# A change to a kernel

A Trainium2 kernel in raw Bass. Each change is traced through the code before it is run; then its result is given, and at the end why.

## The inputs

From the reference program:

~~~python
D_MODEL = 1024
BATCH = 1
SEQ = 128
DEPTH = 1
DEC_BATCH = 1
DEC_SEQ = 512
PAST_LEN = 256
GRID_W = 64
ATT_WIDTH = D_MODEL // 2
CONV_WIDTH = D_MODEL - ATT_WIDTH
HEAD_DIM = 64
N_ATT_HEADS = ATT_WIDTH // HEAD_DIM
CONV_K = 3
WIN_ROWS_MAX = 8
WIN_COLS = 16
COL_BLOCK = 16
KEY_SPAN = COL_BLOCK + WIN_COLS
N_COL_BLOCKS = GRID_W // COL_BLOCK
CTX_Q_BLOCK = 128
N_GROUPS = 4
EXPERTS_PER_GROUP = 4
N_EXPERTS = N_GROUPS * EXPERTS_PER_GROUP
TOP_K = 2
D_EXPERT = D_MODEL // 4
ALPHA = (2 * DEPTH) ** 0.25
BETA = (8 * DEPTH) ** -0.25
LN_EPS = 1e-5
NEG_INF = -1e30
kernel_name = "hybrid_natten_shortconv_hmoe_diffusion_step"
_drawn_inputs = setup_inputs
def setup_inputs(seed: int = 0) -> dict:
    key = jax.random.key(seed)
    ks = jax.random.split(key, 22)
    D = D_MODEL
    mix = ATT_WIDTH + CONV_WIDTH
    def nrm(k, shape, s):
        return s * jax.random.normal(k, shape, jnp.float32)
    return {
        "x_prompt": nrm(ks[0], (BATCH, SEQ, D), 1.0),
        "x_sample": nrm(ks[1], (DEC_BATCH, DEC_SEQ, D), 1.0),
        "cache_k": nrm(ks[2], (DEC_BATCH, DEPTH, N_ATT_HEADS, PAST_LEN, HEAD_DIM), 1.0),
        "cache_v": nrm(ks[3], (DEC_BATCH, DEPTH, N_ATT_HEADS, PAST_LEN, HEAD_DIM), 1.0),
        "c": nrm(ks[4], (DEC_BATCH, D), 1.0),
        "c_ctx": nrm(ks[5], (D,), 1.0),
        "w_ada": nrm(ks[6], (DEPTH, D, 6 * D), 0.5 * D ** -0.5),
        "b_ada": nrm(ks[7], (DEPTH, 6 * D), 0.02),
        "w_in": nrm(ks[8], (DEPTH, D, 3 * ATT_WIDTH + 3 * CONV_WIDTH), D ** -0.5),
        "conv_w": nrm(ks[9], (DEPTH, CONV_K, CONV_WIDTH), CONV_K ** -0.5),
        "rpb": nrm(ks[10], (DEPTH, N_ATT_HEADS, 2 * WIN_ROWS_MAX - 1, 2 * WIN_COLS - 1), 0.1),
        "w_out": nrm(ks[11], (DEPTH, mix, D), BETA * mix ** -0.5),
        "ln1_g": 1.0 + nrm(ks[12], (DEPTH, D), 0.02),
        "ln1_b": nrm(ks[13], (DEPTH, D), 0.02),
        "w_router_group": nrm(ks[14], (DEPTH, D, N_GROUPS), D ** -0.5),
        "b_router_group": nrm(ks[15], (DEPTH, N_GROUPS), 0.01),
        "w_router_expert": nrm(ks[16], (DEPTH, D, N_EXPERTS), D ** -0.5),
        "b_router_expert": nrm(ks[17], (DEPTH, N_EXPERTS), 0.01),
        "w_expert_in": nrm(ks[18], (DEPTH, N_EXPERTS, D, 2 * D_EXPERT), D ** -0.5),
        "w_expert_out": nrm(ks[19], (DEPTH, N_EXPERTS, D_EXPERT, D), BETA * D_EXPERT ** -0.5),
        "ln2_g": 1.0 + nrm(ks[20], (DEPTH, D), 0.02),
        "ln2_b": nrm(ks[21], (DEPTH, D), 0.02),
    }
def setup_inputs(seed=0):
    import zlib
    import numpy as np
    out = dict(_drawn_inputs(seed))
    spreads = {}
    factors = {'cache_k': 8.0,
     'cache_v': 6.845,
     'rpb': 64.0,
     'ln1_g': 2.789,
     'b_router_group': 159.06,
     'b_router_expert': 45.259,
     'ln2_g': 25.804,
     'ln2_b': 23.994,
     'ln1_b': 3.844}
    for name, (base, spread) in spreads.items():
        noise = np.random.default_rng([zlib.crc32(name.encode()), seed]).standard_normal(out[name].shape)
        drawn = base * np.exp(spread * noise) if base else spread * noise
        out[name] = __import__('jax').numpy.asarray(drawn.astype(out[name].dtype))
    for name, factor in factors.items():
        out[name] = (out[name] * factor).astype(out[name].dtype)
    return out
~~~

## The kernel

This version passes the check below. Parts that the changes do not touch are left out, as marked.

~~~python
import concourse.bass as bass
from concourse import mybir
from contextlib import ExitStack
def build(nc, ins, outs):
    fp32 = mybir.dt.float32
    fp32r = mybir.dt.float32r
    i32 = mybir.dt.int32
    ALU = mybir.AluOpType
    ACT = mybir.ActivationFunctionType
    AX = mybir.AxisListType
    NS = ins["x_sample"].shape[1]
    NP = ins["x_prompt"].shape[1]
    D = ins["x_sample"].shape[2]
    TOK = NS + NP
    P = 128
    KD = D // P
    NT = TOK // P
    TS = NS // P
    HEADS, PAST, DH = ins["cache_k"].shape[2:]
    AW = HEADS * DH
    HP = HEADS // 2
    GRID = 64
    ROWS = NS // GRID
    NB, CB, SPAN = 4, 16, 32
# ... lines 25 to 27 left out
    NE = ins["w_expert_in"].shape[1]
    NG = 4
    EG = NE // NG
    DE = ins["w_expert_out"].shape[2]
    CH = 512
# ... lines 33 to 35 left out
    CAP = P
    MORE = (2 * TOK) // CAP
    SLOTS = (NE + MORE) * CAP
    NA = 2 * 6
    RP0 = CB
# ... lines 41 to 52 stand in the diff
    C_CH = C_BACK + P
    C_COL = C_CH + NE + MORE + 1
    C_END = C_COL + P
    ctx = ExitStack()
    with ctx:
        def sb(name, shape, dt=fp32):
            return ctx.enter_context(nc.sbuf_tensor(name, shape, dt))
        def sem(name):
            return ctx.enter_context(nc.semaphore(name))
# ... lines 62 to 67 left out
        uni = sb("uni", [P, 11264])
        cond_r = sb("cond_r", [P, KD, 4], fp32r)
        const = sb("const", [P, C_END])
# ... lines 71 to 84 stand in the diff
        back = const[:, C_BACK:C_BACK + P]
        tri = const[:, C_TRI:C_TRI + P]
        mask3 = const[:, C_MASK:C_MASK + 3 * SPAN].rearrange("p (a k) -> p a k", a=3)
        def dram(name, shape, dt=fp32):
            return nc.dram_tensor(name, shape, dt, kind="Internal").ap()
        def dap(t, offset, pattern):
            return bass.AP(tensor=t.tensor, offset=offset, ap=pattern)
# ... lines 92 to 95 left out
        h2_dram = dram("h2_rows", (TOK, D))
# ... lines 97 to 123 left out
        ln1_g = uni[:, 3 * D:4 * D]
        ln1_b = uni[:, 4 * D:5 * D]
        h2_rows = uni[:, 5200:5200 + 2 * D].rearrange("p (b d) -> p b d", b=2)
# ... lines 127 to 141 stand in the diff
        aT_lo = act_lo[:, 2 * D:2 * D + 4 * P].rearrange("p (b k t) -> p b k t", b=2, k=2)
# ... lines 143 to 203 left out
        s_rpz = sem("rpb_pad_zeroed")
# ... lines 205 to 228 left out
        s_wrl = sem("router_weights_loaded")
# ... lines 230 to 240 left out
        s_h2c = sem("h2_T_ready")
# ... lines 242 to 253 stand in the diff
        s_hgt = sem("rows_transposed_for_expert")
# ... lines 255 to 271 left out
        s_ovg = sem("overflow_rows_gathered")
        s_ovs = sem("overflow_rows_stored")
        s_fv = sem("final_vectors_loaded")
        s_fy = [sem(f"final_rows_gathered_{n}") for n in range(NT)]
        s_fg = sem("first_rows_weighted")
# ... lines 277 to 306 left out
        T_ORDER = [NT - 1] + list(range(NT - 1))
# ... lines 308 to 310 left out
        def _(sp):
# ... lines 312 to 393 left out
            for n, t in enumerate(T_ORDER):
                sp.wait_ge(s_fin[n], 1)
                dst = outs["y_prompt"][0] if t == NT - 1 else outs["y_sample"][0][t * P:(t + 1) * P, :]
                sp.dma_start(dst, x1[:, t, :]).then_inc(s_done, 16)
# ... lines 398 to 400 left out
        def _(pool):
# ... lines 402 to 408 stand in the diff
            pool.dma_start(rp_dram, rp_pad[0:HEADS * DR, :]).then_inc(s_rp, 16)
            pool.wait_ge(s_rp, 32)
            for h in range(HEADS):
                for a in range(3):
                    src = dap(rp_dram, h * DR * RPW + RP0 - CB + 8 * a, [[1, CB], [RPW, DR], [1, SPAN]])
                    pool.dma_start(bias_t[CB * h:CB * h + CB, a, :, :], src).then_inc(s_bt, 16)
            pool.dma_start(ck_nat.rearrange("p a (h d) -> p a h d", h=HEADS)[:, 0],
                           ins["cache_k"][0, 0][:, 0:P, :].rearrange("h t d -> t h d")).then_inc(s_ck, 16)
# ... lines 417 to 425 stand in the diff
            pool.dma_start(bias_dram, bias_t.rearrange("p a r k -> p (a r k)")).then_inc(s_bd, 16)
            pool.wait_ge(s_bd, 16)
            def load_bias(h):
                if h >= 2:
                    pool.wait_ge(s_nm, NB * (h - 1))
                for a in range(3):
                    src = dap(bias_dram, h * CB * 3 * TW + a * TW,
# ... lines 433 to 445 left out
            for n, t in enumerate(T_ORDER):
                pool.wait_ge(s_xn, n + 1)
                nc.gpsimd.tensor_tensor(x1[:, t, :], x1[:, t, :], ln1_g, ALU.mult).then_inc(s_plc, 1)
                pool.wait_ge(s_h2, n + 1)
                pool.dma_start(h2_dram[t * P:(t + 1) * P, :], h2_rows[:, n % 2, :]).then_inc(s_h2s[n % 2], 16)
                pool.wait_ge(s_plc, n + 1)
                nc.gpsimd.tensor_tensor(x1[:, t, :], x1[:, t, :], ln1_b, ALU.add).then_inc(s_x1, 1)
            pool.wait_ge(s_lc, 1)
            pool.wait_ge(s_x1, NT)
# ... lines 455 to 462 stand in the diff
            for c in range(NE + 4):
                if c < NE:
                    if c >= 2:
                        pool.wait_ge(s_hgt, c - 1)
                    gather(c, c % 2, list_s[:, c:c + 1])
                if c >= 4:
# ... lines 469 to 481 stand in the diff
            for b in range(2):
                pool.wait_ge(s_yst[b], 16 * (NE // 2))
# ... lines 484 to 493 stand in the diff
                    pool.wait_ge(s_fv, 64)
                y1 = fin_y[:, n, 0, :]
                nc.gpsimd.tensor_tensor(y1, y1, fin_v[:, cond_of(T_ORDER[n]), :], ALU.mult).then_inc(s_fm, 1)
            def add_shift(n):
                pool.wait_ge(s_fw, n)
                xt = x1[:, T_ORDER[n], :]
                nc.gpsimd.tensor_tensor(xt, xt, fin_v[:, 3, :], ALU.add).then_inc(s_fin[n], 1)
# ... lines 501 to 511 left out
        def _(act):
# ... lines 513 to 663 left out
            def h2_copy(n):
                act.wait_ge(s_h2t, n + 1)
                if n >= 1:
                    act.wait_ge(s_lg, n)
                else:
                    act.wait_ge(s_mlo, HP + 1)
                nc.scalar.activation(h2_T[:, 0:4, :], PS[:, 4, :].rearrange("p (k t) -> p k t", k=4), ACT.Copy)
                nc.scalar.activation(h2_T[:, 4:8, :], PS[:, 5, :].rearrange("p (k t) -> p k t", k=4), ACT.Copy).then_inc(s_h2c, 1)
            def root(n):
                act.wait_ge(s_var, n + 1)
                nc.scalar.activation(std[:, n % 2:n % 2 + 1], mv[:, n % 2, 1:2], ACT.Sqrt, bias=eps).then_inc(s_std, 1)
            def normed(n):
                act.wait_ge(s_nb, n + 1)
                nc.scalar.activation(x1[:, T_ORDER[n], :], ln_t[:, n % 2, :], ACT.Identity, bias=nbias[:, n % 2:n % 2 + 1],
# ... lines 678 to 684 stand in the diff
            def expert_whi(e, h):
                b = e % 2
                if e < 2:
                    act.wait_ge(s_mo, NT)
                else:
                    act.wait_ge(s_hid, e - 1)
                act.wait_ge(s_raw[b][h], 16 * (NCH // 2 + e // 2 + 1))
                half = slice(h * 4 * CH, (h + 1) * 4 * CH)
                nc.scalar.activation(w_hi[:, b, half], raw[:, b, half], ACT.Copy).then_inc((s_whi, s_whp)[h], 1)
# ... lines 694 to 705 left out
            def half_tanh(c, b):
                act.wait_ge(s_hid, c + 1)
                nc.scalar.activation(sil[:, 0, :], PS[:, b, 0:DE], ACT.Tanh, scale=0.5).then_inc(s_ex, 1)
            def act_hi_copy(c, b):
                act.wait_ge(s_at, c + 1)
                nc.scalar.activation(aT_hi[:, b, :, :], PS[:, 4, 0:2 * P].rearrange("p (k t) -> p k t", k=2), ACT.Copy).then_inc(s_ahi, 1)
            def y_copy(c):
                b = c % 2
                act.wait_ge(s_y, c + 1)
# ... lines 715 to 727 stand in the diff
                    y_copy(c - 2)
# ... lines 729 to 742 left out
            with act.If(more > 0):
                act.wait_ge(s_yst[1], 16 * (NE // 2))
                with act.Fori(0, more) as i:
# ... lines 746 to 757 left out
                    nc.scalar.activation(wo_hi, raw_o[:, 1, :].rearrange("p (k n) -> p k n", k=2), ACT.Copy).then_inc(s_ohi, 1)
# ... lines 759 to 762 left out
                    nc.scalar.activation(y_sb[:, 1, :], PS[:, 6:8, :].rearrange("p a n -> p (a n)"), ACT.Copy).then_inc(s_ya, 1)
# ... lines 764 to 770 stand in the diff
            for n in range(NT):
# ... lines 772 to 780 left out
        def _(dve):
            chain = [0]
            def link(ins_):
                chain[0] += 1
                ins_.then_inc(s_dv, 1)
                dve.wait_ge(s_dv, chain[0])
# ... lines 787 to 931 left out
            def inverse(n):
                b = n % 2
                dve.wait_ge(s_std, n + 1)
                link(V.reciprocal(rstd[:, b:b + 1], std[:, b:b + 1]))
            def scaled(dst, src, n, g, b_):
# ... lines 937 to 944 stand in the diff
                    if n == 0:
                        dve.wait_ge(s_cache, 32)
                    link(V.tensor_scalar(lin_a[:, j, :], lin_a[:, j, :], 1.0, None, ALU.add))
# ... lines 948 to 957 left out
                V.tensor_tensor(row, PS[:, b:b + 2, :].rearrange("p a n -> p (a n)"), gate_a[:, j, :], ALU.mult).then_inc(s_mor, 1)
                dve.wait_ge(s_mor, n + 1)
                link(V.scalar_tensor_tensor(out=row, in0=x1[:, t, :], scalar=ALPHA, in1=row, op0=ALU.mult, op1=ALU.add))
                moments(row, n)
                inverse(n)
# ... lines 963 to 968 stand in the diff
                else:
                    dve.wait_ge(s_whp, e + 1)
# ... lines 971 to 1035 stand in the diff
            link(V.tensor_reduce(ov, above, AX.X, ALU.add))
            ends = rt[:, 1180:1180 + NE]
            steps = [ends, rt[:, 30:30 + NE]]
            src = ov
            for i in range(4):
                dst, w = steps[(i + 1) % 2], 1 << i
                V.tensor_copy(dst[:, 0:w], src[:, 0:w])
                link(V.tensor_tensor(dst[:, w:NE], src[:, w:NE], src[:, 0:NE - w], ALU.add))
                src = dst
# ... lines 1045 to 1074 stand in the diff
                                 const[:, C_IOTA:C_IOTA + MORE].unsqueeze(2).to_broadcast([P, MORE, NE]), ALU.is_le))
            link(V.tensor_reduce(over_f[:, 1:1 + MORE], le, AX.X, ALU.add))
# ... lines 1077 to 1084 stand in the diff
                                ALU.subtract).then_inc(s_olo, 1)
            def gathered_lo(c, b):
                dve.wait_ge(s_ghi, c + 1)
                V.tensor_tensor(hgT_lo[:, b, :, :], PS[:, 2:4, :].rearrange("p a (k t) -> p (a k) t", k=4),
                                hgT_hi[:, b, :, :].bitcast(fp32), ALU.subtract).then_inc(s_glo, 1)
            def silu_times_up(c, b):
# ... lines 1091 to 1096 left out
                V.scalar_tensor_tensor(out=sil[:, 2, :], in0=sil[:, 1, :], scalar=0.5, in1=PS[:, b, DE:2 * DE],
                                       op0=ALU.mult, op1=ALU.mult).then_inc(s_sl, 1)
            def act_lo_sub(c, b):
# ... lines 1100 to 1107 stand in the diff
                if c >= 1:
# ... lines 1109 to 1114 left out
                if c + 2 < NE:
# ... lines 1116 to 1121 stand in the diff
                    expert_wlo(i + NE, 1, 0)
                    expert_wlo(i + NE, 1, 1)
# ... lines 1124 to 1126 left out
                    act_lo_sub(i + NE, 1)
# ... lines 1128 to 1134 stand in the diff
                xt = x1[:, T_ORDER[n], :]
                link(V.scalar_tensor_tensor(out=xt, in0=xt, scalar=ALPHA, in1=fin_y[:, n, 0, :], op0=ALU.mult, op1=ALU.add))
# ... lines 1137 to 1158 left out
        def _(pe):
# ... lines 1160 to 1283 left out
            def values(u):
# ... lines 1285 to 1295 left out
                else:
# ... lines 1297 to 1299 left out
                    for j in range(4):
                        h = 2 * j + u - UNITS
                        mm = T.matmul(PS[r:r + DH, 6, j * P:(j + 1) * P], stage[:, 0, h * DH:(h + 1) * DH],
# ... lines 1303 to 1309 left out
            for u in range(NU + 3):
                if u < NU:
                    scores(u)
                if u == 1:
                    for m in range(HP):
                        mm = T.transpose(PS[:, 6, m * P:(m + 1) * P], kT[:, m, NS:TOK], ident)
# ... lines 1316 to 1322 left out
            def mix_out(n):
                t = T_ORDER[n]
                if n >= 2:
                    pe.wait_ge(s_mor, n - 1)
# ... lines 1327 to 1335 stand in the diff
            def turn_h2(n):
                pe.wait_ge(s_h2, n + 1)
                if n >= 1:
                    pe.wait_ge(s_h2c, n)
                for k in range(KD):
# ... lines 1341 to 1370 stand in the diff
                else:
                    pe.wait_ge(s_hg[b], 16 * (c // 2 + 1))
                if not isinstance(c, int) or c >= 1:
                    pe.wait_ge(s_glo, c)
                for k in range(KD):
                    mm = T.transpose(PS[:, 2 + k // 4, (k % 4) * P:(k % 4 + 1) * P], hg[:, b, k * P:(k + 1) * P], ident)
                mm.then_inc(s_hgt, 1)
            def up_half(c, b, h):
# ... lines 1379 to 1386 left out
                for k in range(4 * h, 4 * h + 4):
                    mm = three(PS[:, b, :], hgT_hi[:, b, k, :], hgT_lo[:, b, k, :], wh[:, k, :], wl[:, k, :], k == 0, k == KD - 1)
                if h == 1:
                    mm.then_inc(s_hid, 1)
            def down(c, b):
# ... lines 1392 to 1395 left out
                for h in range(2):
                    for k in range(2):
                        mm = three(PS[:, 6 + h, :], aT_hi[:, b, k, :], aT_lo[:, b, k, :], wo_hi[:, k, h * CH:(h + 1) * CH],
                                   wo_lo[:, k, h * CH:(h + 1) * CH], k == 0, k == 1)
                mm.then_inc(s_y, 1)
            def turn_act(c, b):
                pe.wait_ge(s_sl, 2 * c + 2)
                if not isinstance(c, int) or c >= 1:
                    pe.wait_ge(s_alo, c)
# ... lines 1405 to 1418 stand in the diff
                    turn_rows(c + 1, (c + 1) % 2)
# ... lines 1420 to 1432 left out
def constants():
    import numpy as np
    P, NE, CAP, NT, MORE, SPAN, CB, NS = 128, 16, 128, 5, 10, 32, 16, 8
    ident = np.eye(P, dtype=np.float32)
    tri = np.triu(np.ones((P, P), np.float32), 1)
# ... lines 1438 to 1440 left out
    for kind in range(3):
        key = k + (32, 8, 0)[kind]
        q = c + (48, 16, 0)[kind]
# ... lines 1444 to 1453 stand in the diff
_INS = ["x_prompt", "x_sample", "cache_k", "cache_v", "c", "c_ctx", "w_ada", "b_ada", "w_in", "conv_w", "rpb", "w_out",
        "ln1_g", "ln1_b", "w_router_group", "b_router_group", "w_router_expert", "b_router_expert", "w_expert_in",
# ... lines 1456 to 1458 left out
def kernel(**inputs):
# ... lines 1460 to 1464 left out
    arrays, ins, outs = {}, {}, {}
# ... lines 1466 to 1468 left out
    for name in _INS + ["const"]:
        a = arrays[f"in_{name}"]
        ins[name] = nc.dram_tensor(f"in_{name}", a.shape, _mybir.dt.from_np(a.dtype), kind="ExternalInput").ap()
    for name, shape in _OUTS:
        outs[name] = nc.dram_tensor(f"out_{name}", shape, _mybir.dt.float32, kind="ExternalOutput").ap()
# ... lines 1474 to 1476 left out
~~~

## The check

Each version is built for the chip and then run in the instruction-level simulator with its race detector on. The run must end, and the outputs must be finite and agree with the reference within bounds. A version can fail by a data race, a semaphore race, a deadlock, NaN or inf, wrong values, a read of memory that it has not written, or a refusal by the build. The simulator fills memory that was never written with NaN and refuses most reads of bytes that still belong to an earlier tile.

## Change 1, to the kernel above

~~~diff
--- before.py
+++ after.py
@@ -41,12 +41,15 @@
     RPW = 64
     DR = 2 * ROWS - 1
     TW = DR * SPAN
+    NR = 24
+    E_AT = 8
+    AWAY = 4096.0
     UNITS = 2 * HP * NB
     NU = UNITS + 2
     C_ID, C_TRI, C_MASK = 0, P, 2 * P
-    C_RANK = C_MASK + 3 * SPAN
-    C_E128 = C_RANK + NG
-    C_OVER = C_E128 + NE
+    C_GROUP = C_MASK + 3 * SPAN
+    C_NUM = C_GROUP + NE
+    C_OVER = C_NUM + NE
     C_TOK = C_OVER + NE
     C_IOTA = C_TOK + NT
     C_BACK = C_IOTA + MORE
@@ -71,14 +74,14 @@
         rows = sb("rows", [P, P])
         cols = sb("cols", [P, P])
         modc = sb("modc", [P, 6 * KD, 2])
-        wr = sb("wr", [P, KD, NG + NE])
-        logits = sb("logits", [P, NT, NG + NE])
+        wr = sb("wr", [P, KD, NR])
+        logits = sb("logits", [P, NT, NR])
         small = sb("small", [P, 96])
         gates = sb("gates", [P, 2, NT])
-        rb = sb("rb", [P, NG + NE])
+        rb = sb("rb", [P, NR])
         over_i = sb("over_i", [P, 1 + MORE], i32)
         over_col = sb("over_col", [P, 1], i32)
-        slot_i = sb("slot_i", [P, 2, NT], i32)
+        slot_i = sb("slot_i", [P, NT, 2], i32)
         PS = ctx.enter_context(nc.psum_tensor("PS", [P, 8, 512], fp32))
         ones = rows
         ident = const[:, C_ID:C_ID + P]
@@ -127,15 +130,29 @@
         ln_t = uni[:, 8 * D:10 * D].rearrange("p (b d) -> p b d", b=2)
         h2_T = uni[:, 10 * D:11 * D].rearrange("p (k t) -> p k t", k=KD)
         rt = uni[:, 9700:11264]
-        slot_hot = uni[:, 8192:8192 + 2 * NT * P].rearrange("p (i s) -> p i s", i=2 * NT)
-        chunk_ge = uni[:, 7248:7248 + 2 * NT * (NE + MORE + 1)].rearrange("p (i c) -> p i c", i=2 * NT)
-        chunk_tok = uni[:, 7520:7520 + 2 * NT * (NE + MORE)].rearrange("p (i c) -> p i c", i=2 * NT)
+        slot_hot = uni[:, 7248:7248 + 4 * P].rearrange("p (b c s) -> p b c s", b=2, c=2)
+        OH = uni[:, 7760:7760 + 2 * NT * NE].rearrange("p (t c e) -> p t c e", t=NT, c=2)
+        chunk_tok = uni[:, 7920:7920 + 4 * NE].rearrange("p (b c e) -> p b c e", b=2, c=2)
+        before = uni[:, 7984:7984 + 2 * NE].rearrange("p (b e) -> p b e", b=2)
+        both = uni[:, 8016:8016 + 2 * NE].rearrange("p (b e) -> p b e", b=2)
+        at_pos = uni[:, 8048:8048 + 2 * NE].rearrange("p (c e) -> p c e", c=2)
+        e_open = uni[:, 8080:8080 + NE]
+        g_top = uni[:, 8096:8096 + 8 * NT].rearrange("p (t j) -> p t j", t=NT)
+        e_top = uni[:, 8136:8136 + 8 * NT].rearrange("p (t j) -> p t j", t=NT)
+        g_at = uni[:, 8176:8184].bitcast(mybir.dt.uint32)
+        place = cols[:, 0:2 * NT].rearrange("p (t c) -> p t c", t=NT)
+        e_num = cols[:, 10:10 + 2 * NT].rearrange("p (t c) -> p t c", t=NT)
+        e_at = cols[:, 20:28].bitcast(mybir.dt.uint32)
+        g_num = cols[:, 28:29]
+        over_hot = uni[:, 8192:8192 + 2 * NT * P].rearrange("p (i s) -> p i s", i=2 * NT)
+        chunk_ge = uni[:, 7248:7248 + 2 * NT * (NE + MORE)].rearrange("p (i c) -> p i c", i=2 * NT)
+        over_tok = uni[:, 7520:7520 + 2 * NT * MORE].rearrange("p (i c) -> p i c", i=2 * NT)
         raw_o = uni[:, 0:2 * 2 * D].rearrange("p (b n) -> p b n", b=2)
         hg = uni[:, 4096:4096 + 2 * D].rearrange("p (b n) -> p b n", b=2)
         y_sb = uni[:, 6144:6144 + 2 * D].rearrange("p (b n) -> p b n", b=2)
         sil = uni[:, 8192:8192 + 3 * DE].rearrange("p (b n) -> p b n", b=3)
         list_s = uni[:, 9480:9480 + NE + MORE].bitcast(i32)
-        slot_f = uni[:, 9510:9510 + 2 * NT].rearrange("p (c t) -> p c t", c=2)
+        slot_f = uni[:, 9510:9510 + 2 * NT]
         hgT_hi = act_hi[:, 0:2 * D].rearrange("p (b k t) -> p b k t", b=2, k=KD)
         hgT_lo = act_lo[:, 0:2 * D].rearrange("p (b k t) -> p b k t", b=2, k=KD)
         aT_hi = act_hi[:, 2 * D:2 * D + 4 * P].rearrange("p (b k t) -> p b k t", b=2, k=2)
@@ -242,12 +259,16 @@
         s_rb = sem("router_biases_loaded")
         s_sl = sem("expert_silu_steps")
         s_lg = sem("logits_sum_ready")
-        s_one = sem("choices_ready")
-        s_pos = sem("positions_ready")
+        s_one = sem("choices_of_tile_ready")
+        s_plr = sem("places_of_tile_ready")
+        s_d12 = sem("gate_exponents_ready")
+        s_pos = sem("positions_of_tile_ready")
         s_slot = sem("slots_ready")
         s_gexp = sem("group_exp_ready")
-        s_hot = sem("list_one_hots_ready")
-        s_lt = sem("list_sums_ready")
+        s_hot = sem("overflow_one_hots_ready")
+        s_ls = sem("list_of_tile_added")
+        s_cnt = sem("counts_ready")
+        s_lt = sem("overflow_list_sums_ready")
         s_lc = sem("list_ready")
         s_rawo = [sem("raw_out_loaded_0"), sem("raw_out_loaded_1")]
         s_hg = [sem("rows_gathered_0"), sem("rows_gathered_1")]
@@ -402,7 +423,9 @@
             nc.gpsimd.memset(rows[:, :], 0.0).then_inc(s_rpz, 1)
             nc.gpsimd.memset(rp_pad, 0.0).then_inc(s_rpz, 1)
             nc.gpsimd.memset(eps, EPS).then_inc(s_rpz, 1)
-            pool.wait_ge(s_rpz, 3)
+            nc.gpsimd.memset(wr[:, :, NG:E_AT], 0.0).then_inc(s_rpz, 1)
+            nc.gpsimd.memset(rb[:, NG:E_AT], -3.0e38).then_inc(s_rpz, 1)
+            pool.wait_ge(s_rpz, 5)
             pool.dma_start(rp_pad[0:HEADS * DR, RP0:RP0 + 2 * CB - 1],
                            ins["rpb"][0].rearrange("h r c -> (h r) c")).then_inc(s_rp, 16)
             pool.wait_ge(s_rp, 16)
@@ -417,9 +440,9 @@
             pool.dma_start(ck_nat.rearrange("p a (h d) -> p a h d", h=HEADS)[:, 1],
                            ins["cache_k"][0, 0][:, P:2 * P, :].rearrange("h t d -> t h d")).then_inc(s_ck, 16)
             pool.dma_start(wr[:, :, 0:NG], ins["w_router_group"][0].rearrange("(k p) n -> p k n", p=P)).then_inc(s_wrl, 16)
-            pool.dma_start(wr[:, :, NG:NG + NE], ins["w_router_expert"][0].rearrange("(k p) n -> p k n", p=P)).then_inc(s_wrl, 16)
+            pool.dma_start(wr[:, :, E_AT:NR], ins["w_router_expert"][0].rearrange("(k p) n -> p k n", p=P)).then_inc(s_wrl, 16)
             pool.dma_start(rb[:, 0:NG], dap(ins["b_router_group"], 0, [[0, P], [1, NG]])).then_inc(s_rb, 16)
-            pool.dma_start(rb[:, NG:NG + NE], dap(ins["b_router_expert"], 0, [[0, P], [1, NE]])).then_inc(s_rb, 16)
+            pool.dma_start(rb[:, E_AT:NR], dap(ins["b_router_expert"], 0, [[0, P], [1, NE]])).then_inc(s_rb, 16)
             pool.wait_ge(s_rows, 1)
             nc.gpsimd.memset(ones[:, :], 1.0).then_inc(s_rpz, 1)
             pool.wait_ge(s_bm, 1)
@@ -455,8 +478,8 @@
             for b in range(2):
                 pool.wait_ge(s_h2s[b], 16 * (NT // 2 + 1 - b))
             def gather(c, b, col):
-                pool.indirect_dma_start(hg[:, b, :], None, h2_dram,
-                                        bass.IndirectOffsetOnAxis(ap=col, axis=0)).then_inc(s_hg[b], 16)
+                pool.indirect_dma_start(hg[:, b, :], None, h2_dram, bass.IndirectOffsetOnAxis(ap=col, axis=0),
+                                        bounds_check=TOK - 1, oob_is_err=False).then_inc(s_hg[b], 16)
             def store_rows(c):
                 pool.wait_ge(s_ya, c + 1)
                 pool.dma_start(y_dram[c * CAP:(c + 1) * CAP, :], y_sb[:, c % 2, :]).then_inc(s_yst[c % 2], 16)
@@ -469,13 +492,14 @@
                     store_rows(c - 4)
             more = overflow_chunks(pool)
             with pool.If(more > 0):
+                pool.wait_ge(s_lc, 2)
                 with pool.Fori(0, more) as i:
                     pool.wait_ge(s_hgt, i + NE)
                     nc.gpsimd.tensor_copy(over_col[:, :], list_s[:, bass.ds(i + NE, 1)]).then_inc(s_ovc, 1)
                     with pool.If(more > 0):
                         pool.wait_ge(s_ovc, i + 1)
-                    pool.indirect_dma_start(hg[:, 1, :], None, h2_dram,
-                                            bass.IndirectOffsetOnAxis(ap=over_col[:, 0:1], axis=0)).then_inc(s_ovg, 16)
+                    pool.indirect_dma_start(hg[:, 1, :], None, h2_dram, bass.IndirectOffsetOnAxis(ap=over_col[:, 0:1], axis=0),
+                                            bounds_check=TOK - 1, oob_is_err=False).then_inc(s_ovg, 16)
                     pool.wait_ge(s_ya, i + (NE + 1))
                     pool.dma_start(y_dram[bass.ds((i + NE) * CAP, CAP), :], y_sb[:, 1, :]).then_inc(s_ovs, 16)
                     pool.wait_ge(s_ovs, 16 * i + 16)
@@ -484,10 +508,9 @@
             pool.wait_ge(s_olo, NE)
             pool.wait_ge(s_slot, 1)
             def token_rows(n):
-                t = T_ORDER[n]
                 for c in range(2):
                     pool.indirect_dma_start(fin_y[:, n, c, :], None, y_dram,
-                                            bass.IndirectOffsetOnAxis(ap=slot_i[:, c, t:t + 1], axis=0)).then_inc(s_fy[n], 16)
+                                            bass.IndirectOffsetOnAxis(ap=slot_i[:, n, c:c + 1], axis=0)).then_inc(s_fy[n], 16)
             def gate_rows(n):
                 pool.wait_ge(s_fs, n + 1)
                 if n == 0:
@@ -678,7 +701,7 @@
                                      scale=rstd[:, n % 2:n % 2 + 1]).then_inc(s_xn, 1)
             root(0)
             normed(0)
-            for n in range(1, NT):
+            for n in range(1, NT - 1):
                 h2_copy(n - 1)
                 root(n)
                 normed(n)
@@ -715,13 +738,16 @@
                 if c >= 2:
                     act.wait_ge(s_yst[b], 16 * (c // 2))
                 nc.scalar.activation(y_sb[:, b, :], PS[:, 6:8, :].rearrange("p a n -> p (a n)"), ACT.Copy).then_inc(s_ya, 1)
+            h2_copy(NT - 2)
             expert_whi(0, 0)
+            root(NT - 1)
+            normed(NT - 1)
             expert_whi(0, 1)
             h2_copy(NT - 1)
-            act.wait_ge(s_one, 1)
+            expert_whi(1, 0)
+            act.wait_ge(s_d12, 1)
             nc.scalar.activation(rt[:, 0:NG * NT], rt[:, 0:NG * NT], ACT.Exp)
             nc.scalar.activation(rt[:, 900:900 + NT], rt[:, 900:900 + NT], ACT.Exp).then_inc(s_gexp, 1)
-            expert_whi(1, 0)
             gathered_hi(0, 0)
             for c in range(NE):
                 if c >= 2:
@@ -764,7 +790,7 @@
             def weight_rows(n):
                 act.wait_ge(s_fy[n], 32)
                 y1 = fin_y[:, n, 0, :]
-                nc.scalar.activation(y1, y1, ACT.Copy, scale=gates[:, 0, T_ORDER[n]:T_ORDER[n] + 1]).then_inc(s_fg, 1)
+                nc.scalar.activation(y1, y1, ACT.Copy, scale=gates[:, 0, n:n + 1]).then_inc(s_fg, 1)
             act.wait_ge(s_slot, 1)
             weight_rows(0)
             weight_rows(1)
@@ -937,8 +963,42 @@
                 b = n % 2
                 link(V.scalar_tensor_tensor(out=dst, in0=src, scalar=mv[:, b, 0:1], in1=g, op0=ALU.subtract, op1=ALU.mult))
                 return V.scalar_tensor_tensor(out=dst, in0=dst, scalar=rstd[:, b:b + 1], in1=b_, op0=ALU.mult, op1=ALU.add)
+            def choose(n):
+                lg = logits[:, n, :]
+                dve.wait_ge(s_lg, n + 1)
+                if n == 0:
+                    dve.wait_ge(s_rb, 32)
+                link(V.tensor_tensor(lg, PS[:, 6, 0:NR], rb[:, :], ALU.add))
+                link(V.max(g_top[:, n, :], lg[:, 0:E_AT]))
+                link(V.max_index(g_at, g_top[:, n, :], lg[:, 0:E_AT]))
+                link(V.tensor_copy(g_num, g_at[:, 0:1]))
+                link(V.tensor_scalar(e_open, const[:, C_GROUP:C_GROUP + NE], g_num, -3.0e38, ALU.not_equal, ALU.mult))
+                link(V.tensor_tensor(e_open, e_open, lg[:, E_AT:NR], ALU.add))
+                link(V.max(e_top[:, n, :], e_open))
+                link(V.max_index(e_at, e_top[:, n, :], e_open))
+                link(V.tensor_copy(e_num[:, n, :], e_at[:, 0:2]))
+                link(V.tensor_tensor(OH[:, n], const[:, C_NUM:C_NUM + NE].unsqueeze(1).to_broadcast([P, 2, NE]),
+                                     e_num[:, n, :].unsqueeze(2).to_broadcast([P, 2, NE]), ALU.is_equal))
+                if n == 0:
+                    link(V.memset(before[:, 0, :], 0.0))
+                link(V.tensor_tensor(both[:, n % 2, :], OH[:, n, 0, :], OH[:, n, 1, :], ALU.add))
+                V.tensor_tensor(before[:, (n + 1) % 2, :], before[:, n % 2, :], both[:, n % 2, :], ALU.add).then_inc(s_one, 1)
+                if n >= 2:
+                    dve.wait_ge(s_ls, n - 1)
+                V.tensor_scalar(chunk_tok[:, n % 2], OH[:, n], const[:, C_TOK + n:C_TOK + n + 1], None, ALU.mult)
+            def put(n):
+                dve.wait_ge(s_pos, n + 1)
+                src = PS[:, 6, 32:32 + NE] if n < 3 else PS[:, n - 1, 0:NE]
+                link(V.tensor_tensor(at_pos, OH[:, n], src.unsqueeze(1).to_broadcast([P, 2, NE]), ALU.mult))
+                link(V.tensor_reduce(place[:, n, :], at_pos, AX.X, ALU.add))
+                if n >= 2:
+                    dve.wait_ge(s_ls, n - 1)
+                V.tensor_tensor(slot_hot[:, n % 2], const[:, C_COL:C_COL + P].unsqueeze(1).to_broadcast([P, 2, P]),
+                                place[:, n, :].unsqueeze(2).to_broadcast([P, 2, P]), ALU.is_equal).then_inc(s_plr, 1)
             for n, t in enumerate(T_ORDER):
                 j = cond_of(t)
+                if n >= 2:
+                    put(n - 2)
                 if n <= 1:
                     dve.wait_ge(s_vec[j], 80 if j == 1 else 48)
                     dve.wait_ge(s_xr[j], 16)
@@ -963,6 +1023,8 @@
                 V.tensor_scalar(nbias[:, n % 2:n % 2 + 1], mv[:, n % 2, 0:1], rstd[:, n % 2:n % 2 + 1], -1.0, ALU.mult,
                                 ALU.mult).then_inc(s_nb, 1)
                 scaled(h2_rows[:, n % 2, :], row, n, lin_a[:, j, :], lin_b[j]).then_inc(s_h2, 1)
+                if n >= 1:
+                    choose(n - 1)
             def expert_wlo(e, b, h):
                 if h == 0:
                     dve.wait_ge(s_whi, e + E0 + 1)
@@ -971,65 +1033,23 @@
                 half = slice(h * 4 * CH, (h + 1) * 4 * CH)
                 V.tensor_tensor(w_lo[:, b, half], raw[:, b, half], w_hi[:, b, half].bitcast(fp32),
                                 ALU.subtract).then_inc((s_wlo, s_wlp)[h], 1)
-            L = logits[:, :, :]
-            dve.wait_ge(s_lg, NT)
+            expert_wlo(0, 0, 0)
+            put(NT - 2)
+            choose(NT - 1)
+            put(NT - 1)
+            dve.wait_ge(s_ls, NT)
+            V.tensor_scalar(list_s[:, 0:NE], PS[:, 7, 0:NE], AWAY, None, ALU.add).then_inc(s_lc, 1)
+            expert_wlo(0, 0, 1)
             dve.wait_ge(s_xn, NT)
-            dve.wait_ge(s_rb, 32)
-            link(V.tensor_tensor(L, PS[:, 6, 0:NT * (NG + NE)].rearrange("p (t n) -> p t n", t=NT),
-                                 rb[:, :].unsqueeze(1).to_broadcast([P, NT, NG + NE]), ALU.add))
-            def tile(at, *dims):
-                n = 1
-                for d in dims:
-                    n *= d
-                v = rt[:, at:at + NT * n]
-                if len(dims) == 1:
-                    return v.rearrange("p (t a) -> p t a", t=NT)
-                return v.rearrange("p (t a b) -> p t a b", t=NT, a=dims[0])
-            gexp, gmax, oh_g = tile(0, NG), tile(100, 1), tile(120, NG)
-            tmp16, e4, oh1, oh2 = tile(200, NG, EG), tile(300, EG), tile(340, EG), tile(380, EG)
-            m1, m2, e4b, tmp4 = tile(420, 1), tile(440, 1), tile(460, EG), tile(500, NG)
-            d12 = rt[:, 900:900 + NT].rearrange("p (t a) -> p t a", t=NT)
-            OH1, OH2, OHS = tile(540, NG, EG), tile(640, NG, EG), tile(740, NG, EG)
-            V.memset(rt[:, 740 + NT * NE:740 + (NT + 1) * NE], 0.0)
-            rank = const[:, C_RANK:C_RANK + NG].unsqueeze(1).to_broadcast([P, NT, NG])
-            def first_of(src, top, dst):
-                link(V.tensor_tensor(dst, src, top.to_broadcast([P, NT, NG]), ALU.is_equal))
-                link(V.tensor_tensor(dst, dst, rank, ALU.mult))
-                link(V.tensor_reduce(tmp4[:, :, 0:1], dst, AX.X, ALU.max))
-                link(V.tensor_tensor(dst, rank, tmp4[:, :, 0:1].to_broadcast([P, NT, NG]), ALU.is_equal))
-            link(V.tensor_reduce(gmax, L[:, :, 0:NG], AX.X, ALU.max))
-            first_of(L[:, :, 0:NG], gmax, oh_g)
-            link(V.tensor_tensor(gexp, L[:, :, 0:NG], gmax.to_broadcast([P, NT, NG]), ALU.subtract))
-            link(V.tensor_tensor(tmp16, L[:, :, NG:NG + NE].rearrange("p t (a b) -> p t a b", a=NG),
-                                 oh_g.unsqueeze(3).to_broadcast([P, NT, NG, EG]), ALU.mult))
-            link(V.tensor_reduce(e4, tmp16.rearrange("p t a b -> p t b a"), AX.X, ALU.add))
-            link(V.tensor_reduce(m1, e4, AX.X, ALU.max))
-            first_of(e4, m1, oh1)
-            link(V.scalar_tensor_tensor(out=e4b, in0=oh1, scalar=-3.0e38, in1=e4, op0=ALU.mult, op1=ALU.add))
-            link(V.tensor_reduce(m2, e4b, AX.X, ALU.max))
-            first_of(e4b, m2, oh2)
-            V.tensor_tensor(d12, m2, m1, ALU.subtract).then_inc(s_one, 1)
-            for src, dst in ((oh1, OH1), (oh2, OH2)):
-                for t in range(NT):
-                    a = V.tensor_tensor(dst[:, t], oh_g[:, t, :].unsqueeze(2).to_broadcast([P, NG, EG]),
-                                        src[:, t, :].unsqueeze(1).to_broadcast([P, NG, EG]), ALU.mult)
-            link(a)
-            V.tensor_tensor(OHS, OH1, OH2, ALU.add).then_inc(s_one, 1)
-            dve.wait_ge(s_gexp, 1)
-            gw = rt[:, 920:920 + 3 * NT].rearrange("p (a t) -> p a t", a=3)
-            d12f = rt[:, 900:900 + NT]
-            link(V.tensor_reduce(gw[:, 0, :], gexp, AX.X, ALU.add))
-            link(V.scalar_tensor_tensor(out=gw[:, 1, :], in0=d12f, scalar=1.0, in1=gw[:, 0, :], op0=ALU.add, op1=ALU.mult))
-            link(V.reciprocal(gates[:, 0, :], gw[:, 1, :]))
-            link(V.tensor_tensor(gates[:, 1, :], gates[:, 0, :], d12f, ALU.mult))
-            pos = rt[:, 1000:1000 + NT * NE].rearrange("p (t e) -> p t e", t=NT)
+            gexp = rt[:, 0:NG * NT].rearrange("p (t a) -> p t a", t=NT)
+            d12 = rt[:, 900:900 + NT]
+            link(V.tensor_tensor(gexp, logits[:, :, 0:NG], g_top[:, :, 0:1].to_broadcast([P, NT, NG]), ALU.subtract))
+            V.tensor_tensor(d12, e_top[:, :, 1], e_top[:, :, 0], ALU.subtract).then_inc(s_d12, 1)
             cnt = rt[:, 1100:1100 + NE]
             ov = rt[:, 1120:1120 + NE]
             base = rt[:, 1140:1140 + NE]
-            big = rt[:, 1200:1200 + NT * NE].rearrange("p (t e) -> p t e", t=NT)
-            dve.wait_ge(s_pos, 1)
-            link(V.tensor_copy(pos, PS[:, 7, 0:NT * NE].rearrange("p (t e) -> p t e", t=NT)))
-            link(V.tensor_copy(cnt, PS[:, 7, NT * NE:(NT + 1) * NE]))
+            dve.wait_ge(s_cnt, 1)
+            link(V.tensor_copy(cnt, PS[:, 6, 64:64 + NE]))
             above = rt[:, 1320:1320 + NE * (NT - 1)].rearrange("p (e j) -> p e j", e=NE)
             link(V.tensor_tensor(above, cnt.unsqueeze(2).to_broadcast([P, NE, NT - 1]),
                                  const[:, C_CH + 1:C_CH + NT].unsqueeze(1).to_broadcast([P, NE, NT - 1]), ALU.is_gt))
@@ -1045,30 +1065,36 @@
             link(V.tensor_tensor(base, ends, ov, ALU.subtract))
             link(V.tensor_scalar(base, base, float(CAP), None, ALU.mult))
             link(V.tensor_tensor(base, base, const[:, C_OVER:C_OVER + NE], ALU.add))
-            link(V.tensor_scalar(big, pos, float(CAP), None, ALU.is_ge))
-            link(V.tensor_tensor(big, big, base.unsqueeze(1).to_broadcast([P, NT, NE]), ALU.mult))
-            link(V.tensor_tensor(pos, pos, big, ALU.add))
-            link(V.tensor_tensor(pos, pos, const[:, C_E128:C_E128 + NE].unsqueeze(1).to_broadcast([P, NT, NE]), ALU.add))
-            for c, oh in ((0, OH1), (1, OH2)):
-                link(V.tensor_tensor(big, pos, oh.rearrange("p t a b -> p t (a b)"), ALU.mult))
-                link(V.tensor_reduce(slot_f[:, c, :], big, AX.X, ALU.add))
+            own = rt[:, 1200:1200 + 2 * NT]
+            far = rt[:, 1220:1220 + 2 * NT]
+            pick = rt[:, 400:400 + 2 * NT * NE].rearrange("p (i e) -> p i e", i=2 * NT)
+            at = place.rearrange("p t c -> p (t c)")
+            link(V.tensor_tensor(pick, OH.rearrange("p t c e -> p (t c) e"), base.unsqueeze(1).to_broadcast([P, 2 * NT, NE]), ALU.mult))
+            link(V.tensor_reduce(own, pick, AX.X, ALU.add))
+            link(V.tensor_scalar(far, at, float(CAP), None, ALU.is_ge))
+            link(V.tensor_tensor(far, far, own, ALU.mult))
+            link(V.tensor_tensor(far, far, at, ALU.add))
+            link(V.scalar_tensor_tensor(out=slot_f, in0=e_num.rearrange("p t c -> p (t c)"), scalar=float(CAP), in1=far,
+                                        op0=ALU.mult, op1=ALU.add))
+            V.tensor_copy(slot_i.rearrange("p t c -> p (t c)"), slot_f).then_inc(s_slot, 1)
+            dve.wait_ge(s_gexp, 1)
+            gw = rt[:, 920:920 + 3 * NT].rearrange("p (a t) -> p a t", a=3)
+            link(V.tensor_reduce(gw[:, 0, :], gexp, AX.X, ALU.add))
+            link(V.scalar_tensor_tensor(out=gw[:, 1, :], in0=d12, scalar=1.0, in1=gw[:, 0, :], op0=ALU.add, op1=ALU.mult))
+            link(V.reciprocal(gates[:, 0, :], gw[:, 1, :]))
+            link(V.tensor_tensor(gates[:, 1, :], gates[:, 0, :], d12, ALU.mult))
             slots = rt[:, 50:50 + 2 * NT]
-            place = rt[:, 70:70 + 2 * NT]
-            slot_v = slot_f.rearrange("p c t -> p (c t)")
-            NC1 = NE + MORE + 1
-            link(V.tensor_tensor(chunk_ge, slot_v.unsqueeze(2).to_broadcast([P, 2 * NT, NC1]),
-                                 const[:, C_CH:C_CH + NC1].unsqueeze(1).to_broadcast([P, 2 * NT, NC1]), ALU.is_ge))
+            over_at = rt[:, 70:70 + 2 * NT]
+            NC1 = NE + MORE
+            link(V.tensor_tensor(chunk_ge, slot_f.unsqueeze(2).to_broadcast([P, 2 * NT, NC1]),
+                                 const[:, C_CH + 1:C_CH + 1 + NC1].unsqueeze(1).to_broadcast([P, 2 * NT, NC1]), ALU.is_ge))
             link(V.tensor_reduce(slots, chunk_ge, AX.X, ALU.add))
-            link(V.scalar_tensor_tensor(out=place, in0=slots, scalar=-float(CAP), in1=slot_v, op0=ALU.mult, op1=ALU.add))
-            link(V.tensor_tensor(chunk_tok, chunk_ge[:, :, 0:NC1 - 1], chunk_ge[:, :, 1:NC1], ALU.subtract))
-            for c in range(2):
-                a = V.tensor_tensor(chunk_tok[:, c * NT:(c + 1) * NT, :], chunk_tok[:, c * NT:(c + 1) * NT, :],
-                                    const[:, C_TOK:C_TOK + NT].unsqueeze(2).to_broadcast([P, NT, NC1 - 1]), ALU.mult)
-            for c in range(2):
-                V.tensor_tensor(slot_hot[:, c * NT:(c + 1) * NT, :],
-                                const[:, C_COL:C_COL + P].unsqueeze(1).to_broadcast([P, NT, P]),
-                                place[:, c * NT:(c + 1) * NT].unsqueeze(2).to_broadcast([P, NT, P]), ALU.is_equal).then_inc(s_hot, 1)
-            V.tensor_copy(slot_i[:, :, :], slot_f).then_inc(s_slot, 1)
+            link(V.scalar_tensor_tensor(out=over_at, in0=slots, scalar=-float(CAP), in1=slot_f, op0=ALU.mult, op1=ALU.add))
+            link(V.tensor_tensor(over_tok, chunk_ge[:, :, NE - 1:NC1 - 1], chunk_ge[:, :, NE:NC1], ALU.subtract))
+            link(V.tensor_tensor(over_tok.rearrange("p (t c) m -> p t c m", c=2), over_tok.rearrange("p (t c) m -> p t c m", c=2),
+                                 const[:, C_TOK:C_TOK + NT].unsqueeze(2).unsqueeze(3).to_broadcast([P, NT, 2, MORE]), ALU.mult))
+            V.tensor_tensor(over_hot, const[:, C_COL:C_COL + P].unsqueeze(1).to_broadcast([P, 2 * NT, P]),
+                            over_at.unsqueeze(2).to_broadcast([P, 2 * NT, P]), ALU.is_equal).then_inc(s_hot, 1)
             over_f = rt[:, 1300:1301 + MORE]
             le = rt[:, 1320:1320 + MORE * NE].rearrange("p (i e) -> p i e", i=MORE)
             link(V.tensor_tensor(le, ends.unsqueeze(1).to_broadcast([P, MORE, NE]),
@@ -1077,8 +1103,6 @@
             link(V.tensor_scalar(over_f[:, 1:1 + MORE], over_f[:, 1:1 + MORE], float(NE - 1), None, ALU.min))
             link(V.tensor_copy(over_f[:, 0:1], ends[:, NE - 1:NE]))
             V.tensor_copy(over_i[:, :], over_f).then_inc(s_over, 1)
-            dve.wait_ge(s_lt, 1)
-            V.tensor_copy(list_s, PS[:, 5, 0:NE + MORE]).then_inc(s_lc, 1)
             def expert_olo(e, b):
                 dve.wait_ge(s_ohi, e + 1)
                 V.tensor_tensor(wo_lo, raw_o[:, b, :].rearrange("p (k n) -> p k n", k=2), wo_hi.bitcast(fp32),
@@ -1100,8 +1124,6 @@
                 dve.wait_ge(s_ahi, c + 1)
                 V.tensor_tensor(aT_lo[:, b, :, :], PS[:, 4, 0:2 * P].rearrange("p (k t) -> p k t", k=2),
                                 aT_hi[:, b, :, :].bitcast(fp32), ALU.subtract).then_inc(s_alo, 1)
-            expert_wlo(0, 0, 0)
-            expert_wlo(0, 0, 1)
             gathered_lo(0, 0)
             expert_wlo(1, 1, 0)
             for c in range(NE):
@@ -1116,6 +1138,8 @@
                     expert_wlo(c + 2, c % 2, 0)
             expert_olo(NE - 1, (NE - 1) % 2)
             act_lo_sub(NE - 1, (NE - 1) % 2)
+            dve.wait_ge(s_lt, 1)
+            V.tensor_scalar(list_s[:, NE:NE + MORE], PS[:, 5, 0:MORE], AWAY, None, ALU.add).then_inc(s_lc, 1)
             more = overflow_chunks(dve)
             with dve.If(more > 0):
                 with dve.Fori(0, more) as i:
@@ -1128,7 +1152,7 @@
             def add_rows(n):
                 dve.wait_ge(s_fg, n + 1)
                 y1, y2 = fin_y[:, n, 0, :], fin_y[:, n, 1, :]
-                V.scalar_tensor_tensor(out=y1, in0=y2, scalar=gates[:, 1, T_ORDER[n]:T_ORDER[n] + 1], in1=y1,
+                V.scalar_tensor_tensor(out=y1, in0=y2, scalar=gates[:, 1, n:n + 1], in1=y1,
                                        op0=ALU.mult, op1=ALU.add).then_inc(s_fs, 1)
             def residual(n):
                 dve.wait_ge(s_fm, n + 1)
@@ -1327,9 +1351,11 @@
                 ts = slice(t * P, (t + 1) * P)
                 for c in range(2):
                     wh, wl = w_slot(w_hi, OUT_N[c]), w_slot(w_lo, OUT_N[c])
+                    if c == 1 and n >= 2:
+                        router(n - 2)
+                    if c == 1 and n >= 3:
+                        fill(n - 3)
                     for k in range(KD):
-                        if n >= 1 and c == 1 and k == KD // 2:
-                            turn_h2(n - 1)
                         mm = three(PS[:, 2 * (n % 2) + c, :], h_hi[:, k, ts], h_lo[:, k, ts], wh[:, k, :], wl[:, k, :],
                                    k == 0, k == KD - 1)
                 mm.then_inc(s_mo, 1)
@@ -1341,30 +1367,47 @@
                     mm = T.transpose(PS[:, 4 + k // 4, (k % 4) * P:(k % 4 + 1) * P], h2_rows[:, n % 2, k * P:(k + 1) * P], ident)
                 mm.then_inc(s_h2t, 1)
             def router(n):
-                t = T_ORDER[n]
                 pe.wait_ge(s_h2c, n + 1)
+                if n >= 1:
+                    pe.wait_ge(s_one, n)
+                if 1 <= n <= 3:
+                    pe.wait_ge(s_plr, n)
                 for k in range(KD):
-                    mm = T.matmul(PS[:, 6, t * (NG + NE):(t + 1) * (NG + NE)], h2_T[:, k, :], wr[:, k, :],
-                                  start=(k == 0), stop=(k == KD - 1))
+                    mm = T.matmul(PS[:, 6, 0:NR], h2_T[:, k, :], wr[:, k, :], start=(k == 0), stop=(k == KD - 1))
                 mm.then_inc(s_lg, 1)
+            def rank(n):
+                pe.wait_ge(s_one, n + 1)
+                out = PS[:, 6, 32:32 + NE] if n < 3 else PS[:, n - 1, 0:NE]
+                T.matmul(out, tri, both[:, n % 2, :], start=True, stop=False)
+                T.matmul(out, ones[:, :], before[:, n % 2, :], start=False, stop=True).then_inc(s_pos, 1)
+            def fill(n):
+                pe.wait_ge(s_plr, n + 1)
+                for c in range(2):
+                    mm = T.matmul(PS[:, 7, 0:NE], slot_hot[:, n % 2, c, :], chunk_tok[:, n % 2, c, :],
+                                  start=(n == 0 and c == 0), stop=(n == NT - 1 and c == 1))
+                mm.then_inc(s_ls, 1)
             pe.wait_ge(s_mlo, HP + 1)
             pe.wait_ge(s_clo, 4)
             pe.wait_ge(s_wlo, E0)
             pe.wait_ge(s_wrl, 32)
+            pe.wait_ge(s_rpz, 6)
             mix_out(0)
-            for n in range(1, NT):
+            mix_out(1)
+            turn_h2(0)
+            for n in range(2, NT):
                 mix_out(n)
-                router(n - 1)
+                turn_h2(n - 1)
+                rank(n - 2)
+            router(NT - 2)
+            fill(NT - 3)
             turn_h2(NT - 1)
+            rank(NT - 2)
             router(NT - 1)
-            oh = rt[:, 740:740 + (NT + 1) * NE].rearrange("p (t e) -> p t e", t=NT + 1)
-            pe.wait_ge(s_one, 2)
-            pe.wait_ge(s_rpz, 4)
-            T.matmul(PS[:, 7, 0:(NT + 1) * NE], tri, oh, start=True, stop=False)
-            for s in range(NT):
-                mm = T.matmul(PS[:, 7, (s + 1) * NE:(NT + 1) * NE], ones[:, :],
-                              oh[:, s, :].unsqueeze(1).to_broadcast([P, NT - s, NE]), start=False, stop=(s == NT - 1))
-            mm.then_inc(s_pos, 1)
+            fill(NT - 2)
+            rank(NT - 1)
+            fill(NT - 1)
+            pe.wait_ge(s_one, NT)
+            T.matmul(PS[:, 6, 64:64 + NE], ones[:, :], before[:, NT % 2, :], start=True, stop=True).then_inc(s_cnt, 1)
             def turn_rows(c, b, over=False):
                 if over:
                     pe.wait_ge(s_ovg, 16 * (c - NE) + 16)
@@ -1405,14 +1448,16 @@
                 for k in range(2):
                     mm = T.transpose(PS[:, 4, k * P:(k + 1) * P], sil[:, 2, k * P:(k + 1) * P], ident)
                 mm.then_inc(s_at, 1)
-            for i in range(2 * NT):
-                if i % NT == 0:
-                    pe.wait_ge(s_hot, i // NT + 1)
-                mm = T.matmul(PS[:, 5, 0:NE + MORE], slot_hot[:, i, :], chunk_tok[:, i, :], start=(i == 0), stop=(i == 2 * NT - 1))
-            mm.then_inc(s_lt, 1)
+            def overflow_list():
+                pe.wait_ge(s_hot, 1)
+                for i in range(2 * NT):
+                    mm = T.matmul(PS[:, 5, 0:MORE], over_hot[:, i, :], over_tok[:, i, :], start=(i == 0), stop=(i == 2 * NT - 1))
+                mm.then_inc(s_lt, 1)
             turn_rows(0, 0)
             for c in range(NE):
                 up_half(c, c % 2, 0)
+                if c == 0:
+                    overflow_list()
                 if c >= 1:
                     turn_act(c - 1, (c - 1) % 2)
                 if c + 1 < NE:
@@ -1444,10 +1489,10 @@
         lo = np.clip(q - 8, 0, 48)
         masks.append(np.where((key >= lo) & (key < lo + 16), 0.0, -1e30).astype(np.float32))
     row = np.concatenate([
-        np.arange(4, 0, -1), np.arange(NE) * CAP, NE * CAP - CAP - np.arange(NE) * CAP]).astype(np.float32)
-    tok = np.arange(NT)[None, :] * P + np.arange(P)[:, None]
+        np.arange(NE) // 4, np.arange(NE), NE * CAP - CAP - np.arange(NE) * CAP]).astype(np.float32)
+    tok = np.array([NT - 1] + list(range(NT - 1)))[None, :] * P + np.arange(P)[:, None] - 4096
     iota = np.arange(MORE)
-    chunks = np.concatenate([np.arange(NE + MORE + 1) * CAP, np.arange(CAP) - CAP])
+    chunks = np.concatenate([np.arange(NE + MORE + 1) * CAP, np.arange(CAP)])
     return np.concatenate([ident, tri, *masks, np.tile(row, (P, 1)), tok.astype(np.float32),
                            np.tile(iota, (P, 1)).astype(np.float32), ident[::-1],
                            np.tile(chunks, (P, 1)).astype(np.float32)], axis=1).astype(np.float32)
~~~

### Trace

1. Hunks in order.
- Constants: NR=24, E_AT=8, AWAY=4096; C_RANK/C_E128 become C_GROUP/C_NUM.
- `wr`, `logits`, `rb` widen to 24 columns; `slot_i` becomes [P,NT,2].
- New views lie in `uni` 7248..8184 and `cols` 0..28; `over_hot`, `over_tok` and a smaller `chunk_ge` are added.
- Semaphores: s_one, s_pos and s_plr count per tile; s_d12, s_ls and s_cnt are new.
- Pool: two pad memsets, `s_rpz` 5 then 6, bounds-checked gathers, `s_lc` 2 before overflow, slots indexed by n.
- ACT: the last tile is moved among the `expert_whi` calls; gates are indexed by n.
- DVE: `choose(n)` and `put(n)` inside the loop; a new slot computation.
- PE: `router`, `rank`, `fill` on banks 6, 2, 3, 7; the overflow list moves to after `up_half(0,0,0)`.
- `constants()`: rows, token order, minus 4096, and columns without `- CAP`.

2. Constants. Row blocks 16+16+16 match C_GROUP, C_NUM, C_OVER, C_TOK. `tok` has 5 columns in T_ORDER = [4,0,1,2,3], and `choose(n)` uses `C_TOK + n`, so column and tile agree. SBUF growth is 128 (wr) + 80 (logits) + 16 (rb) + 48 (const) bytes, 272 in all: small.

3. Pads. Can an unwritten `wr` or `rb` column be read? Columns 4..7 get 0.0 and -3.0e38. Router DMAs follow `pool.wait_ge(s_rpz, 5)`, PE waits `s_rpz` 6 and `s_wrl` 32, DVE waits `s_rb` 32. Pad logits are -3e38, finite. `V.max` has 8 inputs and 16 inputs. Closed.

4. Choice arithmetic. `(C_GROUP not_equal g_num) * -3e38` leaves 0 on the chosen group's four experts; adding the logit stays finite. The top two of 16 are the two best there. The index goes uint32 to fp32 by `tensor_copy`. `OH[:, n]` is [P,2,16]. Every dependent read follows a `link`; `before[(n+1)%2]` has only s_one, but linked waits on later DVE instructions stand before its next read in `choose(n+1)`.

5. Position. `tri` is strictly upper, so `tri.T @ both` counts earlier tokens of the tile; `ones.T @ before` adds earlier tiles. The two choices of a token differ, so no slot collides. The slot is 128e+place, plus, for place>=128, 1920-128e plus the overflow start: 2048+(place-128)+..., correct.

6. List. A filled slot sums to tok-4096, plus AWAY gives tok. An empty slot gives 4096, above TOK-1=639, and is skipped by the gather. place>=128 matches no column 0..127. Overflow: thresholds 128..3328 give `slots` = floor(slot/128), `over_at` in 0..127; `over_tok` pairs indices 15..24 with 16..25, ten chunks. The sizes fit: `chunk_ge` ends at 7508, `over_tok` runs 7520..7620.

7. Skipped rows of `hg` keep old bytes. Are they NaN? `hg[:,0]` is 4096..5120, exactly `ln1_b`, written. `hg[:,1]` is 5120..6144, where 5200 onward is `h2_rows`; 5120..5200 was last written, if ever, by lines left out. Rows of empty slots produce y rows that no `slot_i` names. Chunks from 2 on keep earlier gathered rows. This 80-column gap stays as a residual risk: the printed lines do not decide it.

8. PE order: mix0, mix1, turn0, mix2 (router0), turn1, rank0, mix3 (router1, fill0), turn2, rank1, mix4 (router2, fill1), turn3, rank2, router3, fill2, turn4, rank3, router4, fill3, rank4, fill4, count.
DVE order: tile 1 ends with choose0; tile 2 starts with put0 and ends with choose1; tile 4 starts with put2 and ends with choose3; then wlo(0,0,0), put3, choose4, put4.

9. Deadlock, first trips. h2_copy(0) needs turn0, which needs s_h2=1 from tile 0. choose0 needs s_lg=1 from router0 in mix2, which needs s_mor 1 and s_h2c 1. put0 needs s_pos=1 from rank0, which needs s_one 1. Closed.

10. Middle: router2 needs s_h2c 3, s_one 2, s_plr 2 (put1, start of tile 3), all earlier than choose2, which waits on it. rank2 needs s_one 3, put2 needs s_pos 3, router3 needs s_plr 3 and s_h2c 4; h2_copy(3) needs s_lg 3. No cycle.

11. Last: ACT runs h2_copy(3), whi(0,0) (s_mo 5), root4, normed4, whi(0,1), h2_copy(4). mix4 needs s_mor 3 and, for its router2 and fill1, s_h2c 3, s_one 2 and s_plr 2, none of which waits for s_mo 5, so s_mo 5 comes. turn4 needs s_h2 5; rank3 s_one 4; router4 s_h2c 5; choose4 s_lg 5 and s_ls 3 (fill2, earlier on PE); rank4 s_one 5; put4; fill4; `s_cnt`. The SP weight loads are left out; no printed line makes them wait for tile 4.

12. Bank 6. Does a router write meet a DVE read? router(n) waits s_one n and, for 1..3, s_plr n; rank3 and rank4 are outside bank 6, so router4 needs no s_plr. rank(n) waits s_one n+1, after choose(n)'s read, and put(n-1)'s read was covered by router(n). Count waits s_one 5. `start=True` of a router clears bits of a finished rank only, since rank's two matmuls are adjacent. The Trainium skill's PSUM page says only bits are cleared, not data.

13. Banks 2, 3, 7. rank3 uses bank 2 after s_one 4, which follows s_mor 4 on DVE; rank4 uses bank 3 likewise. turn_rows(0) into 2/3 follows s_lc, hence put4. Bank 7 has one start, at fill0, and no other writer until fill4; DVE reads it at s_ls 5.

14. Double buffers. choose(n) overwrites before[(n+1)%2], read by rank(n-1): choose(n) waits for router(n), behind rank(n-1) on PE, and the TensorE page says matmuls complete in program order. `chunk_tok` and `slot_hot` wait s_ls n-1, which is fill(n-2). Closed.

15. Overlays. `list_s` (9480) lies in ln_t[1]; its last ACT reader normed(3) precedes h2_copy(4) on ACT's FIFO, which leads to s_ls 5. `rt` and `over_hot` follow s_xn 5. Is `over_hot` overwritten by `sil`? half_tanh(0) needs s_hid 1, incremented in up_half(0,0,1), behind overflow_list on PE. `y_sb[:,1]` covers OH and over_tok, but y_copy(1) needs s_y 2, after s_hot and later DVE work. Other uses of `cols` and of `uni` 7248.. in attention are left out.

16. Moved read: gates are now computed after `s_slot`, yet weight_rows waits `s_slot`. It also waits s_fy[n], whose gathers follow `pool.wait_ge(s_olo, NE)`, incremented by DVE after gates. Closed.

17. s_lc: the second increment follows DVE's expert loop and s_lt 1; the pool waits for 2 only for overflow, after its own loop. Both increments are DVE's, in order. over_i is still produced before the loop. No cycle.

18. No fault is found in the printed lines. The riskiest new access is the stale part of `hg[:,1]` in skipped rows, closed only by `h2_rows` from 5200 on and by no slot naming the result; the next is bank 6 sharing, closed by `pe.wait_ge(s_plr, n)`. The forecast is a pass.

Verdict before the run: it passes the check (chance of passing: 73 in 100).

### Result

The version produced NaN or inf.

~~~text
NonfiniteError: PS has 204 nan elements, 0.1556396484375%
~~~

## Trying a fix

Step 7 found it. Of 131072 values, two banks as in PS[:, 2:4, :], 204 are NaN: likely 34 skipped rows times six unwritten columns within `hg[:, 1, 0:80]`. The bounds-checked gather exposed them. They need initializing before `gather(1, ...)`; `hg[:, 0]` is covered by `ln1_b`.

~~~diff
--- before.py
+++ after.py
@@ -478,4 +478,6 @@
             for b in range(2):
                 pool.wait_ge(s_h2s[b], 16 * (NT // 2 + 1 - b))
+            nc.gpsimd.memset(hg[:, 1, 0:80], 0.0).then_inc(s_plc, 1)
+            pool.wait_ge(s_plc, NT + 1)
             def gather(c, b, col):
                 pool.indirect_dma_start(hg[:, b, :], None, h2_dram, bass.IndirectOffsetOnAxis(ap=col, axis=0),
~~~

The zeros fill `uni` 5120 to 5200, and `h2_rows` covers the rest of `hg[:, 1]`. The memset stands behind the same waits that protected the gather, and `s_plc` reaching NT + 1 orders it before the gather's writes. Pool alone uses that semaphore in the printed lines, so its new count should disturb nothing. The remaining risk is a fault later in the expert or overflow part that the NaN hid. Chance of passing: 85 in 100.

The patched version passed the check.

The run confirms that giving the 80 columns a value removes the NaN and that no further fault stops the check; the patched version was not run on a chip. The split into 34 rows and six columns guesses at left-out lines, and no run tested it. The patch removes the undefined read and keeps the whole change, but it alters only rows that no `slot_i` names. It therefore quiets the check and mends no output. It adds one order: Pool waits for the memset before its first gather.

## Why change 1 failed

The rule is that every byte of a buffer needs a writer before a read of the whole buffer whose result is read on, as the transposed rows in `PS` are here, since the simulator fills unwritten memory with NaN. Before the change an empty slot's list entry summed to 0, so the gather filled its row with token row 0. After the change that entry is 4096, beyond `TOK - 1`, so the gather leaves the row as it was, and in `hg[:, 1]` some of the first 80 columns had no value yet.

Each token's values stay in its own output row through the expert, and no `slot_i` names an empty slot. A chip would therefore most likely discard whatever stale bytes it held, and mainly the checker objects.

The trace in hindsight. Step 7 reached the place and then let it go. It noted that "5120..5200 was last written, if ever, by lines left out" and called it a residual risk. Step 18 then closed it with `h2_rows` from 5200 on and with no slot naming the result. Neither closes it. The first says nothing about the 80 columns. The second protects the output, while the check also fails on NaN met on the way.

The printed code showed the danger. `T.transpose(... hg[:, b, ...])` reads the whole buffer, skipped rows included, and no printed writer covers the gap.

Step 7's remark that chunks from 2 on keep earlier gathered rows is also too broad: a row skipped in chunk 1 and again in chunk 3 keeps the gap's bytes.

To carry over. When a change lets an indirect gather skip out-of-range rows, check that every byte of each destination buffer has a writer before its first full read. That the result is never used does not satisfy a checker that rejects NaN on the way.
